# A change to a kernel

A Trainium2 kernel in Tile. Each change is traced through the code before it is run; then its result is given, and at the end why.

## The inputs

From the reference program:

~~~python
D_MODEL = 1024
BATCH = 1
SEQ = 1024
DEPTH = 2
CHUNK = 64
ROPE_THETA = 500000.0
DN_ALPHA = (2 * DEPTH) ** 0.25
DN_BETA = (8 * DEPTH) ** -0.25
LN_EPS = 1e-5
RMS_EPS = 1e-6
A_HEADS = 8
A_HEAD_DIM = 64
A_WIDTH = A_HEADS * A_HEAD_DIM
A_DECAY_RANK = 64
A_ICLR_RANK = 64
A_GN_EPS = 64e-5
B_HEADS = 8
B_HEAD_DIM = 64
B_WIDTH = B_HEADS * B_HEAD_DIM
B_KV_RANK = 128
IDX_HEADS = 8
IDX_DIM = 32
TOPK_MAX = 256
Q_BLOCK = 128
C_HEADS = 4
C_KEY_DIM = 128
C_VAL_DIM = 256
C_KEY_WIDTH = C_HEADS * C_KEY_DIM
C_VAL_WIDTH = C_HEADS * C_VAL_DIM
C_GATE_RANK = 16
C_GATE_NORM = 16.0
A_SHIFT_SIZES = [A_WIDTH, A_WIDTH, A_WIDTH, A_DECAY_RANK, A_ICLR_RANK]
EVEN_REST_SIZES = [A_WIDTH, B_WIDTH, B_KV_RANK, IDX_HEADS * IDX_DIM, IDX_DIM, IDX_HEADS, B_WIDTH]
EVEN_SHIFT = sum(A_SHIFT_SIZES)
EVEN_IN = EVEN_SHIFT + sum(EVEN_REST_SIZES)
EVEN_OUT_IN = A_WIDTH + B_WIDTH
ODD_SIZES = [C_KEY_WIDTH, C_KEY_WIDTH, C_VAL_WIDTH, C_GATE_RANK, C_VAL_WIDTH]
N_ODD = DEPTH // 2
~~~

The reference program's inputs, by name, type and shape:

~~~text
x: float32 [1, 1024, 1024]
positions: int32 [1, 1024]
e_w_in: float32 [1, 1024, 3624]
a_mu: float32 [1, 1664]
a_w0: float32 [1, 512]
a_w2: float32 [1, 64, 512]
a_a0: float32 [1, 512]
a_a2: float32 [1, 64, 512]
a_kk_scale: float32 [1, 512]
a_ka: float32 [1, 512]
a_rk: float32 [1, 8, 64]
a_gn_g: float32 [1, 512]
a_gn_b: float32 [1, 512]
b_kv_norm_g: float32 [1, 128]
b_wuk: float32 [1, 128, 64]
b_wuv: float32 [1, 128, 64]
e_w_out: float32 [1, 1024, 1024]
o_w_in: float32 [1, 1024, 3088]
c_g2: float32 [1, 16, 512]
c_g_bias: float32 [1, 512]
c_norm_g: float32 [1, 256]
o_w_out: float32 [1, 1024, 1024]
ln_g: float32 [2, 1024]
ln_b: float32 [2, 1024]
~~~

## The kernel

This version passes the check below. Parts that the changes do not touch are left out, as marked.

~~~python
import math
from contextlib import ExitStack
import concourse.bass as bass
import concourse.tile as tile
from concourse import mybir
from concourse._compat import with_exitstack
F32 = mybir.dt.float32
F32R = mybir.dt.float32r
BF = mybir.dt.bfloat16
I32 = mybir.dt.int32
I16 = mybir.dt.int16
AF = mybir.ActivationFunctionType
ALU = mybir.AluOpType
AX = mybir.AxisListType
TWO_PI = [6.28125, 0.00193023681640625, 5.070363179981996e-06]
PSUM = bass.MemoryType.PSUM
DRAM = bass.MemoryType.DRAM
P = 128
SEQ = 1024
NT = 8
D = 1024
NK = 8
CH = 64
TOPK = 256
ALPHA = 4 ** 0.25
LN_EPS = 1e-5
RMS_EPS = 1e-6
GN_EPS = 64e-5
BIG = 1e30
FMIN = -3.0e38
C_R, C_K, C_V, C_WA = 0, 512, 1024, 1536
C_GA, C_QB, C_IX, C_GB = 1664, 2176, 2688, 3112
N_IX = 424
O_Q, O_K, O_V, O_GD, O_G = 0, 512, 1024, 2048, 2064
INV = [1.0, 0.1939227432012558, 0.03760603070259094, 0.007292664609849453,
       0.0014142135623842478, 0.00027424818836152554, 5.3182957344688475e-05, 1.0313385246263351e-05]
@with_exitstack
def trunk(ctx: ExitStack, tc: tile.TileContext, x, positions, e_w_in, a_mu, a_w0, a_w2, a_a0, a_a2,
# ... lines 39 to 41 left out
    V, A, G, PE = nc.vector, nc.scalar, nc.gpsimd, nc.tensor
    f32 = lambda ap: ap.bitcast(F32)
    def dump(name, ap):
        if dbg and name in dbg:
            nc.sync.dma_start(dbg[name], ap)
    x2, out2 = x[0], out[0]
    ewi, ewo, owi, owo = e_w_in[0], e_w_out[0], o_w_in[0], o_w_out[0]
    cp = ctx.enter_context(tc.tile_pool(name="cp", bufs=1))
    dram = ctx.enter_context(tc.tile_pool(name="dram", bufs=1, space=DRAM))
    def ct(shape, dt, name):
        return cp.tile(shape, dt, name=name)
# ... lines 53 to 70 left out
    def open_psum(name, dn, **bank):
        if psum:
            psum["ctx"].close()
        es = ExitStack()
        ctx.callback(es.close)
        psum.update(ctx=es, pool=es.enter_context(tc.tile_pool(name=name, bufs=1, space=PSUM)), dn=dn, bank=bank)
    def dtile():
        return psum["pool"].tile([P, 1024], F32, name="dn", tag="dn", bufs=psum["dn"])
    def ptile(tag, bufs=None):
        return psum["pool"].tile([P, 512], F32, name=tag, tag=tag, bufs=psum["bank"].get(tag, 1))
    open_psum("ps0", 2, tr=2, ix=2)
    pp = ptile("tr")
    PE.transpose(pp[:, :P], prow, ident)
    V.tensor_copy(par, pp[:, :48])
# ... lines 85 to 88 left out
    def rsqrt(pool, xin, n, tag):
        y = pool.tile([P, n], F32, name=tag + "y", tag=tag + "y", bufs=2)
        xh = pool.tile([P, n], F32, name=tag + "h", tag=tag + "h", bufs=2)
        u = pool.tile([P, n], F32, name=tag + "u", tag=tag + "u", bufs=2)
        V.tensor_scalar(u.bitcast(I32), xin.bitcast(I32), 1, None, op0=ALU.logical_shift_right)
        V.tensor_scalar(y.bitcast(I32), u.bitcast(I32), -1.0, float(0x5f3759df), op0=ALU.mult, op1=ALU.add)
        V.tensor_scalar(xh, xin, -0.5, None, op0=ALU.mult)
        for _ in range(4):
            V.tensor_mul(u, y, y)
            V.tensor_mul(u, u, xh)
            V.scalar_tensor_tensor(y, u, 1.5, y, op0=ALU.add, op1=ALU.mult)
        return y
    def wload(wr, w, c0, n, k, raws=3, bufs=9, rows=None):
        raw = wr.tile([P, 512], F32, name="wraw", tag="wraw", bufs=raws)[:, :n]
        nc.sync.dma_start(raw, w[k * P:(k + 1) * P, c0:c0 + n] if rows is None else rows)
        hi = wr.tile([P, 512], F32R, name="whi", tag="whi", bufs=bufs)[:, :n]
        lo = wr.tile([P, 512], F32R, name="wlo", tag="wlo", bufs=bufs)[:, :n]
        A.copy(hi, raw)
        G.tensor_sub(lo, raw, f32(hi))
        return hi, lo
    def wblock(wr, w, c0, n):
        return [wload(wr, w, c0, n, k) for k in range(NK)]
    def mm_fm(pst, wb, cs, ah, al, half):
        sl = slice(half * 512, half * 512 + 512)
        for k in range(NK):
            wh, wl = wb[k]
            PE.matmul(pst, wh[:, cs], ah[:, k, sl], start=(k == 0), stop=False)
            PE.matmul(pst, wh[:, cs], al[:, k, sl], start=False, stop=False)
            PE.matmul(pst, wl[:, cs], ah[:, k, sl], start=False, stop=(k == NK - 1))
    def mm_tm(pst, wb, n, ah, al, t):
        sl = slice(t * P, (t + 1) * P)
        for k in range(NK):
            wh, wl = wb[k]
            PE.matmul(pst, ah[:, k, sl], wh, start=(k == 0), stop=False)
            PE.matmul(pst, ah[:, k, sl], wl, start=False, stop=False)
            PE.matmul(pst, al[:, k, sl], wh, start=False, stop=(k == NK - 1))
    def transpose_split(src, ah, al, t, k0=0, nk=NK):
        for q in range(0, nk, 4):
            n = min(4, nk - q)
            pt = ptile("tr")
            for j in range(n):
                PE.transpose(pt[:, j * P:(j + 1) * P], src[:, (q + j) * P:(q + j + 1) * P], ident)
            v3 = pt.rearrange("p (j q) -> p j q", q=P)[:, :n]
            h = ah[:, k0 + q:k0 + q + n, t * P:(t + 1) * P]
            A.copy(h, v3)
            V.tensor_sub(al[:, k0 + q:k0 + q + n, t * P:(t + 1) * P], v3, f32(h))
    d_rkv = dram.tile([3, 4, P, SEQ], F32, name="d_rkv")
    d_gate = dram.tile([8, P, SEQ], F32, name="d_gate")
    d_q = dram.tile([NT, P, 512], F32, name="d_q")
    d_y = dram.tile([8, P, SEQ], F32, name="d_y")
    d_h1 = dram.tile([SEQ, D], F32, name="d_h1")
    def scope():
        es = ExitStack()
        ctx.callback(es.close)
        return es
    wa_ctx = scope()
    dsa_ctx, sc_ctx, big_ctx = scope(), scope(), scope()
    wa = wa_ctx.enter_context(tc.tile_pool(name="wap", bufs=1)).tile([P, SEQ], F32, name="wa")
    dsa = dsa_ctx.enter_context(tc.tile_pool(name="dsa", bufs=1, side="right"))
    scp = sc_ctx.enter_context(tc.tile_pool(name="scp", bufs=1, side="right"))
    big = big_ctx.enter_context(tc.tile_pool(name="big", bufs=1, side="right"))
    wr = big_ctx.enter_context(tc.tile_pool(name="wr", bufs=1, side="right"))
    xh = big.tile([P, NK, SEQ], F32R, name="xh")
    xl = big.tile([P, NK, SEQ], F32R, name="xl")
    KH2 = dsa.tile([P, SEQ], F32R, name="KH2")
    KL2 = dsa.tile([P, SEQ], F32R, name="KL2")
    v_tm = dsa.tile([P, NT, CH], F32, name="v_tm")
    wi_s = dsa.tile([P, NT, 8], F32, name="wi_s")
# ... lines 157 to 160 left out
    sc = scp.tile([P, tot], F32, name="sc")
    bias_s = dsa.tile([P, tot], BF, name="bias_s")
    with tc.tile_pool(name="t0", bufs=2) as t0_p:
        for t in range(NT):
            xt = t0_p.tile([P, D], F32, name="xt")
            (nc.sync if t % 2 else nc.scalar).dma_start(xt, x2[t * P:(t + 1) * P, :])
            transpose_split(xt, xh, xl, t)
    t1_ctx = scope()
    t1 = t1_ctx.enter_context(tc.tile_pool(name="t1", bufs=1))
    cs = ct([P, NT, 8], F32, "cs")
# ... lines 171 to 179 left out
    MAGIC = 12582912.0
    V.tensor_scalar(rn_t, ang, 1.0 / (2 * math.pi), MAGIC, op0=ALU.mult, op1=ALU.add)
    V.tensor_scalar(rn_t, rn_t, MAGIC, None, op0=ALU.subtract)
# ... lines 183 to 188 left out
    A.activation(sn, ang, AF.Sin)
    A.activation(cs, ang, AF.Sin, scale=0.5)
    V.tensor_mul(cs, cs, cs)
    V.tensor_scalar(cs, cs, -2.0, 1.0, op0=ALU.mult, op1=ALU.add)
    def rope(X, nt, nh, half, t0, step):
        sh = [P, nt, nh, half]
        c = cs[:, t0:t0 + nt, None, ::step].to_broadcast(sh)
        s = sn[:, t0:t0 + nt, None, ::step].to_broadcast(sh)
        x1, x2_ = X[:, :, :, 0:half], X[:, :, :, half:2 * half]
        m = [t1.tile([P, 256], F32, name=f"rp{i}", tag=f"rp{i}")[:, :nt * nh * half].rearrange(
            "p (t h f) -> p t h f", t=nt, h=nh) for i in range(4)]
# ... lines 200 to 208 left out
    ixt = t1.tile([P, NT, N_IX], F32, name="ixt")
    wb = wblock(wr, ewi, C_IX, N_IX)
    ssq = ct([P, NT], F32, "ssq")
    sq_scr = t1.tile([P, P], F32, name="sq_scr", tag="cn", bufs=2)
    for t in range(NT):
        pt = dtile()
        mm_tm(pt[:, :N_IX], wb, N_IX, xh, xl, t)
        A.copy(ixt[:, t, :], pt[:, :N_IX])
        A.activation(sq_scr, ixt[:, t, 0:P], AF.Square, accum_out=ssq[:, t:t + 1])
    V.tensor_scalar(ssq, ssq, 1.0 / P, RMS_EPS, op0=ALU.mult, op1=ALU.add)
    rs8 = rsqrt(cp, ssq, NT, "rsq8")
    ktm = t1.tile([P, NT, CH], F32, name="ktm")
    for t0 in (0, 4):
        pk = ptile("ix")
        for t in range(t0, t0 + 4):
            cn = t1.tile([P, P], F32, name="cn", tag="cn", bufs=2)
            V.tensor_scalar(cn, ixt[:, t, 0:P], rs8[:, t:t + 1], None, op0=ALU.mult)
            pt = ptile("tr")
            PE.transpose(pt[:, :P], cn, ident)
            cT = t1.tile([P, P], F32, name="cT", tag="cT", bufs=2)
            A.activation(cT, pt[:, :P], AF.Copy, scale=par[:, KVG:KVG + 1])
            PE.matmul(pk[:, (t - t0) * P:(t - t0 + 1) * P], cT, wkv, start=True, stop=True)
        pk3 = pk.rearrange("p (t q) -> p t q", q=P)
# ... lines 232 to 234 left out
    k4 = [t1.tile([P, SEQ], F32R, name=f"k4{z}", tag="sp4", bufs=2).rearrange("p (t a d) -> p t a d", a=2, d=CH)
# ... lines 236 to 239 left out
    for z, dst in ((0, KH2), (1, KL2)):
        for t0 in (0, 4):
            pt = ptile("tr")
            for t in range(t0, t0 + 4):
                PE.transpose(pt[:, (t - t0) * P:(t - t0 + 1) * P], f32(k4[z][:, t].rearrange("p a d -> p (a d)")), ident)
# ... lines 245 to 248 left out
    kiT = t1.tile([P, SEQ], F32R, name="kiT")
    ki4 = t1.tile([P, SEQ], F32R, name="ki4", tag="sp4", bufs=2).rearrange("p (t a b d) -> p t a b d", a=2, b=2, d=32)
# ... lines 251 to 253 left out
    for t0 in (0, 4):
        pt = ptile("tr")
        for t in range(t0, t0 + 4):
            PE.transpose(pt[:, (t - t0) * P:(t - t0 + 1) * P], f32(ki4[:, t].rearrange("p a b d -> p (a b d)")), ident)
        A.copy(kiT[:, t0 * P:(t0 + 4) * P], pt)
    wb = wblock(wr, ewi, C_QB, 512)
    for t0 in (0, 4):
        q4 = t1.tile([P, 4, 512], F32, name="q4", tag="q4")
        for t in range(4):
            pt = dtile()
            mm_tm(pt[:, :512], wb, 512, xh, xl, t0 + t)
            A.copy(q4[:, t, :], pt[:, :512])
        rope(q4.rearrange("p t (h d) -> p t h d", d=CH), 4, 8, 8, t0, 1)
        nc.sync.dma_start(d_q[t0:t0 + 4].rearrange("t p c -> p t c"), q4)
    def index_queries(t):
        qiT = t1.tile([P, 8, P], F32R, name="qiT", tag="qiT", bufs=2)
        qs = t1.tile([P, SEQ], F32R, name="qs", tag="sp4", bufs=2).rearrange("p (h a b d) -> p h a b d", a=2, b=2, d=32)
        qb = ixt[:, t, P:P + 256].rearrange("p (h d) -> p h d", d=32)[:, :, None, :].to_broadcast([P, 8, 2, 32])
        A.copy(qs[:, :, 0], qb)
        V.tensor_sub(qs[:, :, 1], qb, f32(qs[:, :, 0]))
        for h0 in (0, 4):
            pt = ptile("tr")
            for h in range(h0, h0 + 4):
                PE.transpose(pt[:, (h - h0) * P:(h - h0 + 1) * P], f32(qs[:, h].rearrange("p a b d -> p (a b d)")), ident)
            A.copy(qiT[:, h0:h0 + 4, :], pt.rearrange("p (h q) -> p h q", q=P))
        return qiT
    def banks(n):
        return [(0, n)] if n <= 512 else [(0, 512), (512, n)]
    for i in range(2, NT):
        n = P * (i + 1)
        acc = sc[:, soff[i]:soff[i] + n]
        qiT = index_queries(i)
        for a, b in banks(n):
            for h in range(8):
                pt = ptile("ix")[:, :b - a]
                PE.matmul(pt, qiT[:, h, :], kiT[:, a:b], start=True, stop=True)
                r = t1.tile([P, 512], F32, name="rl", tag="rl", bufs=3)[:, :b - a]
# ... lines 291 to 296 left out
        V.memset(acc[0:CH, n - CH:n], FMIN)
    dump("sc", sc)
    dump("v_tm", v_tm.rearrange("p t c -> p (t c)"))
    t1_ctx.close()
    if stop == "idx":
        return
    t2_ctx = scope()
    t2 = t2_ctx.enter_context(tc.tile_pool(name="t2", bufs=1))
    def shift_out(dst, pt, f):
        A.activation(dst, pt, AF.Copy, scale=drv[:, OMU + f:OMU + f + 1])
        V.scalar_tensor_tensor(dst[:, 1:SEQ], pt[:, 0:SEQ - 1], par[:, MU + f:MU + f + 1], dst[:, 1:SEQ],
                               op0=ALU.mult, op1=ALU.add)
    for n, c0 in enumerate((C_WA, C_R, C_K, C_V)):
        wb = wblock(wr, ewi, c0, P if n == 0 else 512)
        for j in range(1 if n == 0 else 4):
            pt = dtile()
            for half in range(2):
                mm_fm(pt[:, half * 512:half * 512 + 512], wb, slice(j * P, (j + 1) * P), xh, xl, half)
            if n == 0:
                shift_out(wa, pt, 12)
                A.activation(wa[0:CH, :], wa[0:CH, :], AF.Tanh)
            else:
                o = t2.tile([P, SEQ], F32, name="sh", tag="sh", bufs=2)
                shift_out(o, pt, (n - 1) * 4 + j)
                nc.sync.dma_start(d_rkv[n - 1, j], o)
    for g, c0 in enumerate((C_GA, C_GB)):
        wb = wblock(wr, ewi, c0, 512)
        for j in range(4):
            pt = dtile()
            for half in range(2):
                mm_fm(pt[:, half * 512:half * 512 + 512], wb, slice(j * P, (j + 1) * P), xh, xl, half)
            th = t2.tile([P, SEQ], F32, name="th", tag="th", bufs=2)
            A.activation(th, pt, AF.Tanh, scale=0.5)
            o = t2.tile([P, SEQ], F32, name="sh", tag="sh", bufs=2)
            V.scalar_tensor_tensor(o, th, 1.0, pt, op0=ALU.add, op1=ALU.mult)
            nc.sync.dma_start(d_gate[g * 4 + j], o)
    NI = NT - 2
    AT = (6, 7)
    ND = NI - len(AT)
    th_ctx = scope()
    th = th_ctx.enter_context(tc.tile_pool(name="thr", bufs=1))
    junk = th.tile([P, SEQ], BF, name="junk")
    ajunk = th.tile([P, SEQ], BF, name="ajunk")
    khi = th.tile([P, tot], I16, name="khi")
    klo = th.tile([P, tot], I16, name="klo")
    cnt = th.tile([P, NI], F32, name="cnt")
    step = th.tile([P, NI], F32, name="step")
    Hc = th.tile([P, NI], F32, name="Hc")
    Lc = th.tile([P, NI], F32, name="Lc")
    nH = th.tile([P, NI], F32, name="nH")
    def rng(i):
        return slice(soff[i], soff[i] + P * (i + 1))
    for i in range(2, NT):
        n = P * (i + 1)
        xs = sc[:, rng(i)].bitcast(I32)
        m = th.tile([P, SEQ], I32, name="km", tag="km", bufs=2)[:, :n]
        V.tensor_scalar(m, xs, 31, 1, op0=ALU.arith_shift_right, op1=ALU.logical_shift_right)
        V.scalar_tensor_tensor(m, m, 0x8000, xs, op0=ALU.bitwise_xor, op1=ALU.bitwise_xor)
# ... lines 355 to 357 left out
    def search(data, c):
        V.memset(c[:, 0:ND], 0.0)
        V.memset(c[:, ND:], 0.5)
        for b in range(15, -1, -1):
            bit, dn = float(1 << b), float(1 << b >> 1)
            for i in range(2, NT):
                x, z = data[:, rng(i)], i - 2
                n = P * (i + 1)
                if i not in AT:
                    V.tensor_scalar(junk[:, :n], x, c[:, z:z + 1], None, op0=ALU.is_ge, op1=ALU.add,
                                    accum_out=cnt[:, z:z + 1])
            lo = slice(0, ND)
            V.tensor_scalar(step[:, lo], cnt[:, lo], float(TOPK), -bit, op0=ALU.is_lt, op1=ALU.mult)
            V.scalar_tensor_tensor(c[:, lo], step[:, lo], dn, c[:, lo], op0=ALU.add, op1=ALU.add)
            for i in AT:
                x, z = data[:, rng(i)], i - 2
                n = P * (i + 1)
                A.activation(ajunk[:, :n], x, AF.Sign, bias=c[:, z:z + 1], accum_out=cnt[:, z:z + 1])
                zz = slice(z, z + 1)
                V.tensor_scalar(step[:, zz], cnt[:, zz], float(2 * TOPK - n), bit, op0=ALU.is_lt, op1=ALU.mult)
                V.scalar_tensor_tensor(c[:, zz], step[:, zz], -dn, c[:, zz], op0=ALU.add, op1=ALU.add)
# ... lines 379 to 381 left out
    for i in range(2, NT):
        n = P * (i + 1)
        d = th.tile([P, SEQ], F32, name="kd", tag="km", bufs=2)[:, :n]
        A.activation(d, khi[:, rng(i)], AF.Identity, scale=131072.0, bias=nH[:, i - 2:i - 1])
        V.tensor_add(d, d, klo[:, rng(i)])
        V.tensor_scalar(klo[:, rng(i)], d, -32768.0, 32767.0, op0=ALU.max, op1=ALU.min)
    search(klo, Lc)
    V.tensor_scalar(Lc, Lc, 32768.0, None, op0=ALU.add)
    cand = th.tile([P, NI], F32, name="cand")
    ci = cand.bitcast(I32)
    Hi = th.tile([P, NI], I32, name="Hi")
    Li = th.tile([P, NI], I32, name="Li")
    V.tensor_copy(Hi, Hc)
    V.tensor_copy(Li, Lc)
    V.scalar_tensor_tensor(Hi, Hi, 16, Li, op0=ALU.logical_shift_left, op1=ALU.bitwise_or)
    V.tensor_scalar(Li, Hi, 31, 1, op0=ALU.arith_shift_right, op1=ALU.logical_shift_right)
    V.tensor_tensor(ci, Hi, Li, op=ALU.bitwise_xor)
    dump("thr", cand)
    need = th.tile([P, NI], F32, name="need")
    for i in range(2, NT):
        n = P * (i + 1)
        xs = sc[:, rng(i)]
        v1 = cand[:, i - 2:i - 1]
        V.tensor_scalar(junk[:, :n], xs, v1, None, op0=ALU.is_gt, op1=ALU.add, accum_out=cnt[:, i - 2:i - 1])
        V.tensor_scalar(need[:, i - 2:i - 1], cnt[:, i - 2:i - 1], -1.0, float(TOPK), op0=ALU.mult, op1=ALU.add)
        eq = th.tile([P, SEQ], F32, name="eq", tag="km", bufs=2)[:, :n]
        pre = th.tile([P, SEQ], F32, name="pre", tag="pre")[:, :n]
        V.tensor_scalar(eq, xs, v1, None, op0=ALU.is_equal)
        V.tensor_tensor_scan(pre, eq, eq, 0.0, op0=ALU.add, op1=ALU.max)
        V.scalar_tensor_tensor(eq, pre, need[:, i - 2:i - 1], eq, op0=ALU.is_le, op1=ALU.mult)
        V.scalar_tensor_tensor(xs, xs, v1, eq, op0=ALU.is_gt, op1=ALU.add)
        V.tensor_scalar(bias_s[:, rng(i)], xs, 1.0, BIG, op0=ALU.subtract, op1=ALU.mult)
    th_ctx.close()
    t2_ctx.close()
    dump("wa", wa)
    big_ctx.close()
    sc_ctx.close()
    if stop == "thr":
        dsa_ctx.close()
        return
    open_psum("ps1", 0, qk=3, tr=2)
    rw_ctx = scope()
    rw = rw_ctx.enter_context(tc.tile_pool(name="rw", bufs=1))
    at_ctx = scope()
    at = at_ctx.enter_context(tc.tile_pool(name="at", bufs=1, side="right"))
    cmask = at.tile([P, 256], BF, name="cmask")
    V.memset(cmask, 0.0)
    V.memset(cmask[0:CH, 192:256], -BIG)
    def attention(i):
        n = P * (i + 1)
        qs = at.tile([P, 8, 2, CH], F32R, name="aqs", tag="aqs")
        qt = at.tile([P, 512], F32, name="qt", tag="qt", bufs=2)
        nc.sync.dma_start(qt, d_q[i])
        q3 = qt.rearrange("p (h d) -> p h d", d=CH)
        A.copy(qs[:, :, 0], q3)
        V.tensor_sub(qs[:, :, 1], q3, f32(qs[:, :, 0]))
        qT = at.tile([P, 8, P], F32R, name="qT", tag="qT")
        for h0 in (0, 4):
            pt = ptile("qk")
            for h in range(h0, h0 + 4):
                PE.transpose(pt[:, (h - h0) * P:(h - h0 + 1) * P], f32(qs[:, h].rearrange("p a d -> p (a d)")), ident)
            A.copy(qT[:, h0:h0 + 4, :], pt.rearrange("p (h q) -> p h q", q=P))
        bias = cmask[:, 256 - n:] if i < 2 else bias_s[:, soff[i]:soff[i] + n]
        mx = at.tile([P, 8, 2], F32, name="mx", tag="mx", bufs=2)
        nm = at.tile([P, 8], F32, name="nm", tag="nm", bufs=2)
        rsum = at.tile([P, 8], F32, name="rsum", tag="rsum", bufs=2)
        po = ptile("po")
        def logits(h):
            s = at.tile([P, SEQ], F32, name="s", tag="s", bufs=3)[:, :n]
            for z, (a, b) in enumerate(banks(n)):
                pt = ptile("qk")[:, :b - a]
                PE.matmul(pt, qT[:, h, :], KH2[:, a:b], start=True, stop=False)
                PE.matmul(pt, qT[:, h, :], KL2[:, a:b], start=False, stop=True)
                V.tensor_tensor_reduce(s[:, a:b], pt, bias[:, a:b], 0.125, -3e38, op0=ALU.add, op1=ALU.max,
                                       accum_out=mx[:, h, z:z + 1])
            V.tensor_scalar(nm[:, h:h + 1], mx[:, h, 0:1], mx[:, h, z:z + 1], -1.0, op0=ALU.max, op1=ALU.mult)
            A.activation(s, s, AF.Exp, bias=nm[:, h:h + 1], accum_out=rsum[:, h:h + 1])
            return s
        nxt = logits(0)
        for h in range(8):
            s = nxt
            if h < 7:
                nxt = logits(h + 1)
            for k0 in range(0, i + 1, 4):
                kn = min(4, i + 1 - k0)
                pt = ptile("qk")
                for kt in range(k0, k0 + kn):
                    PE.transpose(pt[:, (kt - k0) * P:(kt - k0 + 1) * P], s[:, kt * P:(kt + 1) * P], ident)
                pT = at.tile([P, 512], F32, name="pT", tag="pT", bufs=2)
                A.copy(pT[:, :kn * P], pt[:, :kn * P])
                for kt in range(k0, k0 + kn):
                    PE.matmul(po[:, h * CH:(h + 1) * CH], pT[:, (kt - k0) * P:(kt - k0 + 1) * P], v_tm[:, kt, :],
                              start=(kt == 0), stop=(kt == i))
            if h % 4 == 3:
                yield
        rinv = at.tile([P, 8], F32, name="rinv", tag="rinv", bufs=2)
        V.reciprocal(rinv, rsum)
        V.tensor_scalar(rinv, rinv, 0.5, None, op0=ALU.mult)
        o = at.tile([P, 8, CH], F32, name="o", tag="o")
        V.tensor_mul(o, po.rearrange("p (h d) -> p h d", d=CH), rinv[:, :, None].to_broadcast([P, 8, CH]))
        g = at.tile([P, 4, P], F32, name="g", tag="g")
        nc.sync.dma_start(g, d_gate[4:8, :, i * P:(i + 1) * P].rearrange("j p t -> p j t"))
        pt = ptile("qk")
        for j in range(4):
            PE.transpose(pt[:, j * P:(j + 1) * P], o[:, 2 * j:2 * j + 2].rearrange("p h d -> p (h d)"), ident)
        V.tensor_mul(g, pt.rearrange("p (j q) -> p j q", q=P), g)
        nc.sync.dma_start(d_y[4:8, :, i * P:(i + 1) * P].rearrange("j p t -> p j t"), g)
    def rt(shape, name, bufs=1, dt=F32, tag=None):
        return rw.tile(shape, dt, name=name, tag=tag or name, bufs=bufs)
    HB = 32
    w2a2 = rt([P, 512], "w2a2")
    nc.sync.dma_start(w2a2[0:CH, :], a_w2[0])
    nc.sync.dma_start(w2a2[CH:, :], a_a2[0])
    bones = rt([P, P], "bones")
    V.memset(bones, 0.0)
    V.memset(bones[0:CH, 0:CH], 1.0)
    V.memset(bones[CH:, CH:], 1.0)
    bsel = rt([P, 2], "bsel")
    V.memset(bsel, 0.0)
    V.memset(bsel[0:CH, 0:1], 0.5)
    V.memset(bsel[CH:, 1:2], 0.5)
    m0 = rt([P, 8, 65], "m0")
    V.memset(m0, 1.0)
    V.memset(m0[:, :, 0:1], 0.0)
    GM = rt([P, P], "GM")
    G.memset(GM, 1.0)
    for z in range(2):
        hz = GM[z * CH:(z + 1) * CH]
        G.affine_select(hz[:, 0:CH], hz[:, 0:CH], pattern=[[1, CH]], compare_op=ALU.is_gt, fill=0.0, base=0,
# ... lines 511 to 516 left out
    V.tensor_scalar(zi, zi, 5, None, op0=ALU.logical_shift_right)
    V.tensor_copy(zf, zi)
    XI = rt([P, 8, HB], "XI")
    G.iota(XI, pattern=[[-4, 8], [1, HB]], base=0, channel_multiplier=0, allow_small_or_imprecise_dtypes=True)
    V.tensor_scalar(XI, XI, zf, -1.0, op0=ALU.is_equal, op1=ALU.mult)
    d_m = [dram.tile([2, 2, 8, HB, HB], F32, name=f"d_m{z}") for z in range(2)]
    d_t = [dram.tile([2, 2, 8, HB, HB], F32, name=f"d_t{z}") for z in range(2)]
# ... lines 524 to 533 left out
    RUV = {}
    def ruv(c):
        if c not in RUV:
            RUV[c] = rt([P, 4, 2, CH], "RUV", 7)
        return RUV[c]
    state = {"S": rt([P, 4, CH], "S_old", 2)}
    V.memset(state["S"], 0.0)
# ... lines 541 to 543 left out
    DEC = -math.exp(-0.5) * 0.5
    RS = [slice(0, CH), slice(CH, P)]
    U_, Y_ = {}, {}
    def prep_a(u):
# ... lines 548 to 557 left out
        def fm(name, tag):
            return rt([P, 4, P], name, 1, tag=tag)
        c8 = lambda a: a.rearrange("p j (c t) -> p (j c) t", t=CH)
        flat = lambda a: a.rearrange("p u t -> p (u t)")
        thw, tha = fm("thw", "f0"), fm("tha", "f1")
        for th, row, bc in ((thw, 0, HW0), (tha, CH, HA0)):
            pt = ptile("tr")
            for j in range(4):
                PE.matmul(pt[:, j * P:(j + 1) * P], w2a2[row:row + CH, j * P:(j + 1) * P],
                          wa[row:row + CH, T0:T0 + P], start=True, stop=True)
            for j in range(4):
                A.activation(th[:, j], pt[:, j * P:(j + 1) * P], AF.Tanh, scale=0.5, bias=drv[:, bc + j:bc + j + 1])
        ld = rt([P, 8, 65], "ld")
        V.memset(ld[:, :, 0:1], 0.0)
        V.tensor_scalar(ld[:, :, 1:65], c8(thw), DEC, DEC, op0=ALU.mult, op1=ALU.add)
        V.tensor_tensor_scan(flat(ld), flat(m0), flat(ld), 0.0, op0=ALU.mult, op1=ALU.add)
        E = rt([P, 8, 65], "E")
# ... lines 575 to 577 left out
        Ei = c8(fm("Ei", "f0"))
        A.activation(Ei, ld[:, :, 1:65], AF.Exp, scale=-1.0)
        kk = fm("kk", "f2")
        for j in range(4):
            A.activation(kk[:, j], k_[:, j], AF.Square, scale=par[:, KKS + j:KKS + j + 1])
        pt = ptile("tr")
        PE.matmul(pt, bones, flat(kk), start=True, stop=True)
        rn = fm("rn", "f3")
        V.tensor_scalar(flat(rn), pt, 1e-24, None, op0=ALU.max)
        A.activation(rn, rn, AF.Ln)
        A.activation(rn, rn, AF.Exp, scale=-0.5)
        for j in range(4):
            V.scalar_tensor_tensor(kk[:, j], k_[:, j], par[:, KKS + j:KKS + j + 1], rn[:, j], op0=ALU.mult, op1=ALU.mult)
        AR = rt([P, 8, P], "AR")
        BK = rt([P, 8, 192], "BK")
# ... lines 593 to 598 left out
        V.tensor_scalar(tha, tha, 0.5, 0.5, op0=ALU.mult, op1=ALU.add)
# ... lines 600 to 606 left out
        for w in range(3):
            c = u * 2 + w
            pt = ptile("tr")
            p3 = pt.rearrange("p (j s d) -> p j s d", s=2, d=CH)
            if w < 2:
# ... lines 612 to 619 left out
            if w == 1:
                pb = ptile("tr")
                for j in range(4):
                    PE.matmul(pb[:, 2 * j:2 * j + 2], rkk[:, j, :], bsel, start=True, stop=True)
                bon = rt([P, 8], "bon", 2)
                A.copy(bon, pb[:, 0:8])
                BV = rt([P, 8, CH], "BV", 3)
                V.tensor_mul(BV, p3.rearrange("p j s d -> p (j s) d"), bon[:, :, None].to_broadcast([P, 8, CH]))
        ST1, MRB, BKT = [], [], []
        MAB = rt([P, 8, CH], "MAB", 2)
        MABv = MAB.rearrange("p (j c) t -> p j c t", c=2)
        for cc in range(2):
# ... lines 632 to 635 left out
            for s in range(2):
                b_, k2_ = RS[s], RS[1 - s]
                pt = ptile("tr")
                for j in range(4):
                    PE.matmul(pt[:, j * P:(j + 1) * P], BK[b_, j * 2 + cc, s * CH:s * CH + P], AR[b_, j * 2 + cc, :],
# ... lines 641 to 645 left out
                A.copy(ST1[cc][b_, :, s, :], AR[b_, cc::2, :])
                pt = ptile("tr")
                for j in range(4):
                    PE.transpose(pt[:, j * CH:(j + 1) * CH], BK[b_, j * 2 + cc, s * CH:s * CH + P], ident[b_, b_])
# ... lines 650 to 656 left out
    def prep_b(u):
        ST1, MRB, BKT, PCs, BV, MAB = U_[u]
        dm, dt_ = d_m[u % 2], d_t[u % 2]
        Mt = rt([P, HB, HB], "Mt")
        for z in range(4):
            nc.sync.dma_start(Mt[z * HB:(z + 1) * HB].rearrange("l p t -> l (p t)"), dm.rearrange("b s u p t -> (b s u) (p t)"))
        Xt = rt([P, 8, HB], "Xt")
        V.tensor_copy(Xt, XI)
        tmp = rt([P, 8 * HB], "itmp")
        for jj in range(HB - 1):
            m, n = jj // 4 + 1, HB - 1 - jj
            sh = [P, m, n]
            tv = tmp[:, :m * n].rearrange("p (m n) -> p m n", n=n)
            V.tensor_mul(tv, Mt[:, jj, None, jj + 1:].to_broadcast(sh), Xt[:, 0:m, jj:jj + 1].to_broadcast(sh))
            V.tensor_sub(Xt[:, 0:m, jj + 1:], Xt[:, 0:m, jj + 1:], tv)
        TT = TTb[u % 2]
        dv = dt_.rearrange("b s u (m z) t -> z (b s u) m t", z=4)
        for z in range(4):
            nc.sync.dma_start(dv[z], Xt[z * HB:(z + 1) * HB])
        for b in range(2):
            for s in range(2):
                nc.sync.dma_start(TT[s * CH + b * HB:s * CH + (b + 1) * HB, :, b * HB:(b + 1) * HB],
                                  dt_[b, s].rearrange("u p t -> p u t"))
        U_[u] = (ST1, MRB, BKT, TT, PCs, BV, MAB)
    def prep_c(u):
        TT, MAB = U_[u][3], U_[u][6]
        Tn = rt([P, 8, HB], "Tn")
        V.transpose(Tn, TT[:, :, 0:HB])
        pt = ptile("zu")
        pv = pt.rearrange("p (u t) -> p u t", t=HB)[:, 0:8]
        Gs = rt([P, 8, HB], "Gs")
        for s in range(2):
            a_, b_ = slice(s * CH, s * CH + HB), slice(s * CH + HB, s * CH + CH)
            for v in range(8):
                PE.matmul(pv[b_, v, :], MAB[a_, v, HB:], Tn[a_, v, :], start=True, stop=True)
        for s in range(2):
            b_ = slice(s * CH + HB, s * CH + CH)
            A.copy(Gs[b_], pv[b_])
        pt = ptile("zu")
        pv = pt.rearrange("p (u t) -> p u t", t=HB)[:, 0:8]
        for s in range(2):
            a_, b_ = slice(s * CH, s * CH + HB), slice(s * CH + HB, s * CH + CH)
            for v in range(8):
                PE.matmul(pv[a_, v, :], Gs[b_, v, :], TT[b_, v, HB:], start=True, stop=True)
        for s in range(2):
            a_ = slice(s * CH, s * CH + HB)
            A.copy(TT[a_, :, HB:], pv[a_])
    def chain(u):
        ST1, MRB, BKT, TT, PCs, BV, MAB = U_.pop(u)
        yps = ptile("yps").rearrange("p (u d) -> p u d", d=CH)
        for cc in range(2):
            c = u * 2 + cc
            R = ruv(c)
# ... lines 710 to 737 left out
            if c < 15:
                PC = PCs[:, cc::2, None].to_broadcast([P, 4, CH])
# ... lines 740 to 748 left out
        V.tensor_reduce(mean, yps, axis=AX.X, op=ALU.add)
# ... lines 750 to 755 left out
        V.tensor_reduce(var, ysq, axis=AX.X, op=ALU.add)
        V.tensor_scalar(var, var, 1.0 / CH, GN_EPS, op0=ALU.mult, op1=ALU.add)
        rs = rsqrt(rw, var, 8, "gn")
        V.tensor_mul(yc, yc, rs[:, :, None].to_broadcast([P, 8, CH]))
        Y_[u] = (yc, BV)
    def finish(u):
        t = u
        yc, BV = Y_.pop(u)
        p1, p2 = ptile("tr"), ptile("tr")
        for j in range(4):
            PE.transpose(p1[:, j * P:(j + 1) * P], yc[:, 2 * j:2 * j + 2].rearrange("p h d -> p (h d)"), ident)
        yf = rt([P, 4, P], "yf", 1)
        for j in range(4):
            A.activation(yf[:, j], p1[:, j * P:(j + 1) * P], AF.Identity, scale=gnp[:, j:j + 1], bias=gnp[:, 4 + j:5 + j])
        for j in range(4):
            PE.transpose(p2[:, j * P:(j + 1) * P], BV[:, 2 * j:2 * j + 2].rearrange("p h d -> p (h d)"), ident)
        V.tensor_add(yf, yf, p2.rearrange("p (j t) -> p j t", t=P))
        g = rt([P, 4, P], "gA", 1)
        nc.sync.dma_start(g, d_gate[0:4, :, t * P:(t + 1) * P].rearrange("j p t -> p j t"))
        V.tensor_mul(yf, yf, g)
        nc.sync.dma_start(d_y[0:4, :, t * P:(t + 1) * P].rearrange("j p t -> p j t"), yf)
    def attn_all():
        for i in range(NT):
            yield from attention(i)
            yield
    ag = attn_all()
    left = 8 * 3
    AS = 4
    def attn_step(n):
        for _ in range(n):
            next(ag, None)
    prep_a(0)
    prep_b(0)
    prep_a(1)
    prep_c(0)
    for u in range(NT):
        chain(u)
        if u + 1 < NT:
            prep_b(u + 1)
        if u + 2 < NT:
            prep_a(u + 2)
        finish(u)
        attn_step(AS)
        if u + 1 < NT:
            prep_c(u + 1)
    for _ in ag:
        pass
    rw_ctx.close()
    at_ctx.close()
    dsa_ctx.close()
    if dbg and "y" in dbg:
        nc.sync.dma_start(dbg["y"], d_y)
    if stop in ("att", "rwkv"):
        return
    def row_bcast(ap):
        return bass.AP(tensor=ap.tensor, offset=ap.offset, ap=[[0, P], [1, D]])
    def load_wout(pool, rp, w, scale):
        wh = pool.tile([P, NK, D], F32R, name="woh")
        wl = pool.tile([P, NK, D], F32R, name="wol")
        for k in range(NK):
            for c in (0, 512):
                raw = rp.tile([P, 512], F32, name="oraw", tag="oraw", bufs=3)
                nc.sync.dma_start(raw, w[k * P:(k + 1) * P, c:c + 512])
                h, l = wh[:, k, c:c + 512], wl[:, k, c:c + 512]
                if scale is not None:
                    G.tensor_scalar(raw, raw, scale(k), None, op0=ALU.mult)
                A.copy(h, raw)
                G.tensor_sub(l, raw, f32(h))
        return wh, wl
    def out_proj(yh, yl, wh, wl):
        pt = dtile()
        for c in (0, 512):
            o = pt[:, c:c + 512]
            for k in range(NK):
                PE.matmul(o, yh[:, k, :], wh[:, k, c:c + 512], start=(k == 0), stop=False)
                PE.matmul(o, yh[:, k, :], wl[:, k, c:c + 512], start=False, stop=False)
                PE.matmul(o, yl[:, k, :], wh[:, k, c:c + 512], start=False, stop=(k == NK - 1))
        return pt
    def layer_norm(pool, pt, res, gb):
        z = pool.tile([P, D], F32, name="z", tag="z", bufs=2)
        V.scalar_tensor_tensor(z, res, ALPHA, pt, op0=ALU.mult, op1=ALU.add)
        stt = pool.tile([P, 2, 6], F32, name="bst", tag="bst", bufs=2)
        for c in range(2):
            V.bn_stats(stt[:, c, :], z[:, c * 512:(c + 1) * 512])
        mv = pool.tile([P, 2], F32, name="mv", tag="mv", bufs=2)
        V.bn_aggr(mv, stt.rearrange("p a b -> p (a b)"))
        ve = pool.tile([P, 1], F32, name="ve", tag="ve", bufs=2)
# ... lines 843 to 846 left out
        G.tensor_add(z, z, gb[1])
        return z
    open_psum("ps2", 2, tr=2)
    h_ctx = scope()
    hp = h_ctx.enter_context(tc.tile_pool(name="hp", bufs=1))
    hh = hp.tile([P, NK, SEQ], F32R, name="hh")
    hl = hp.tile([P, NK, SEQ], F32R, name="hl")
    o_ctx = scope()
    op = o_ctx.enter_context(tc.tile_pool(name="op", bufs=1))
    def ln_params(pool, i):
        gb = [pool.tile([P, D], F32, name=f"ln{z}") for z in range(2)]
        nc.scalar.dma_start(gb[0], row_bcast(ln_g[i]))
        nc.scalar.dma_start(gb[1], row_bcast(ln_b[i]))
        return gb
    gb = ln_params(op, 0)
    wh, wl = load_wout(op, op, ewo, None)
    for t in range(NT):
        ts = slice(t * P, (t + 1) * P)
        yh = op.tile([P, NK, P], F32R, name="yh", tag="yh", bufs=1)
        yl = op.tile([P, NK, P], F32R, name="yl", tag="yl", bufs=1)
        yt = op.tile([P, NK, P], F32, name="yt", tag="yt", bufs=2)
# ... lines 868 to 870 left out
        xr = op.tile([P, D], F32, name="xr", tag="xr", bufs=2)
        nc.scalar.dma_start(xr, x2[ts, :])
        pt = out_proj(yh, yl, wh, wl)
        z = layer_norm(op, pt, xr, gb)
        nc.sync.dma_start(d_h1[ts, :], z)
        transpose_split(z, hh, hl, t)
    o_ctx.close()
    if dbg and "h1" in dbg:
        nc.sync.dma_start(dbg["h1"], d_h1)
    if stop == "l0":
        return
    g_ctx = scope()
    gp = g_ctx.enter_context(tc.tile_pool(name="gp", bufs=1, side="right"))
    qg = gp.tile([P, 4, SEQ], F32, name="qg")
    kg = gp.tile([P, 4, SEQ], F32, name="kg")
    vg = gp.tile([P, NT, D], F32, name="vg")
    dl = gp.tile([P, 4, NT, 2], F32, name="dl")
    w1_ctx = scope()
    wr = w1_ctx.enter_context(tc.tile_pool(name="wr1", bufs=1, side="right"))
    l_ctx = scope()
    lp = l_ctx.enter_context(tc.tile_pool(name="lp", bufs=1, side="right"))
    wg = [wload(wr, owi, O_GD, 16, k) for k in range(NK)]
    pt = dtile()
    for half in range(2):
        mm_fm(pt[0:16, half * 512:half * 512 + 512], wg, slice(0, 16), hh, hl, half)
    gdT = lp.tile([16, SEQ], F32, name="gdT")
    A.copy(gdT, pt[0:16, :])
    g2 = lp.tile([16, 512], F32, name="g2")
    nc.scalar.dma_start(g2, c_g2[0])
    m1 = lp.tile([P, SEQ], F32, name="m1")
# ... lines 901 to 903 left out
    for h in range(4):
        pt = dtile()
        for half in range(2):
            PE.matmul(pt[:, half * 512:half * 512 + 512], g2[:, h * P:(h + 1) * P], gdT[:, half * 512:half * 512 + 512],
                      start=True, stop=True)
        bc = par[:, GBI + h:GBI + h + 1]
        A.activation(eb[:, h], pt, AF.Abs, bias=bc)
        V.tensor_scalar(la[:, h], pt, bc, 0.0, op0=ALU.add, op1=ALU.min)
    for h in range(4):
        A.activation(eb[:, h], eb[:, h], AF.Exp, scale=-1.0)
    for h in range(4):
        A.activation(eb[:, h], eb[:, h], AF.Ln, bias=1.0)
    for h in range(4):
# ... lines 917 to 921 left out
        V.tensor_sub(b4[:, :, 0, :], b4[:, :, 0, :], dl[:, h, :, 0:1].to_broadcast([P, NT, CH]))
        A.activation(la[:, h], b, AF.Exp, scale=1.0 / 16)
        A.activation(b, b, AF.Exp, scale=-1.0 / 16)
    dlf = dl.rearrange("p h t c -> p (h t c)")
    A.activation(dlf, dlf, AF.Exp, scale=1.0 / 16)
    for z, (c0, dst, ex) in enumerate(((O_Q, qg, la), (O_K, kg, eb))):
        wb = wblock(wr, owi, c0, 512)
        for j in range(4):
            pt = dtile()
            for half in range(2):
                mm_fm(pt[:, half * 512:half * 512 + 512], wb, slice(j * P, (j + 1) * P), hh, hl, half)
            V.scalar_tensor_tensor(dst[:, j], pt, float(P ** -0.5) if z == 0 else 1.0, ex[:, j], op0=ALU.mult, op1=ALU.mult)
    for c in (0, 512):
        wb = wblock(wr, owi, O_V + c, 512)
        for t in range(NT):
            pt = dtile()
            mm_tm(pt[:, 0:512], wb, 512, hh, hl, t)
            A.copy(vg[:, t, c:c + 512], pt[:, 0:512])
    l_ctx.close()
    t3_ctx = scope()
    t3 = t3_ctx.enter_context(tc.tile_pool(name="t3", bufs=1, side="right"))
    for g in range(2):
        wb = wblock(wr, owi, O_G + 512 * g, 512)
        for j in range(4):
            pt = dtile()
            for half in range(2):
                mm_fm(pt[:, half * 512:half * 512 + 512], wb, slice(j * P, (j + 1) * P), hh, hl, half)
            th = t3.tile([P, SEQ], F32, name="th3", tag="th3", bufs=2)
            A.activation(th, pt, AF.Tanh, scale=0.5)
            o = t3.tile([P, SEQ], F32, name="sg3", tag="sg3", bufs=2)
            V.scalar_tensor_tensor(o, th, 1.0, pt, op0=ALU.add, op1=ALU.mult)
            nc.sync.dma_start(d_gate[g * 4 + j], o)
    t3_ctx.close()
    w1_ctx.close()
    h_ctx.close()
    open_psum("ps3", 2, tr=2)
    ga_ctx = scope()
    ga = ga_ctx.enter_context(tc.tile_pool(name="ga", bufs=1))
    gb = ln_params(ga, 1)
    cngh = ga.tile([P, 2], F32, name="cngh")
    V.tensor_scalar(cngh, par[:, CNG:CNG + 2], 0.5, None, op0=ALU.mult)
    wh, wl = load_wout(ga, ga, owo, lambda k: cngh[:, k % 2:k % 2 + 1])
    tri = ga.tile([P, 4, P], I32, name="tri")
    trf = ga.tile([P, 4, P], F32, name="trf")
# ... lines 966 to 969 left out
    for z in range(2):
        a_ = ga.tile([P, 4, P], F32, name=f"att{z}")
        V.memset(a_, 0.0)
        att_b.append(a_)
    dd = ga.tile([P, 4, NT], F32, name="dd")
    V.tensor_mul(dd[:, :, 0:NT - 1], dl[:, :, 0:NT - 1, 1], dl[:, :, 1:NT, 0])
    Sg = None
    for t in range(NT):
        ts = slice(t * P, (t + 1) * P)
        pa = ptile("att")
        for h in range(4):
            PE.matmul(pa[:, h * P:(h + 1) * P], kg[:, h, ts], qg[:, h, ts], start=True, stop=True)
        aT = att_b[t % 2]
        V.copy_predicated(aT, tri, pa.rearrange("p (h t) -> p h t", t=P))
        po = dtile()
        for h in range(4):
            o = po[:, h * 256:(h + 1) * 256]
# ... lines 987 to 989 left out
        if t < NT - 1:
            ptr = ptile("tr")
            for h in range(4):
                PE.transpose(ptr[:, h * P:(h + 1) * P], kg[:, h, ts], ident)
            kT = ga.tile([P, 4, P], F32, name="kT", tag="kT", bufs=2)
            A.copy(kT, ptr.rearrange("p (h d) -> p h d", d=P))
            pk = dtile()
            for h in range(4):
                PE.matmul(pk[:, h * 256:(h + 1) * 256], kT[:, h, :], vg[:, t, h * 256:(h + 1) * 256], start=True, stop=True)
            Sn = ga.tile([P, 4, 256], F32, name="Sg", tag="Sg", bufs=2)
            pk3 = pk.rearrange("p (h d) -> p h d", d=256)
            if t == 0:
                for h in range(4):
                    A.activation(Sn[:, h], pk3[:, h], AF.Copy, scale=dd[:, h, t:t + 1])
            else:
                V.tensor_add(Sn, pk3, Sg)
                for h in range(4):
                    A.activation(Sn[:, h], Sn[:, h], AF.Copy, scale=dd[:, h, t:t + 1])
            Sg = Sn
        ssg = ga.tile([P, 4], F32, name="ssg", tag="ssg", bufs=2)
        y = ga.tile([P, D], F32, name="yg", tag="yg", bufs=1)
# ... lines 1011 to 1016 left out
        g = ga.tile([P, NK, P], F32, name="gg", tag="gg", bufs=2)
        nc.sync.dma_start(g, d_gate[:, :, ts].rearrange("j p t -> p j t"))
        yh = ga.tile([P, NK, P], F32R, name="yh3", tag="yh3", bufs=1)
        yl = ga.tile([P, NK, P], F32R, name="yl3", tag="yl3", bufs=1)
        for q in range(2):
            ptr = ptile("tr")
            for j in range(4):
                PE.transpose(ptr[:, j * P:(j + 1) * P], y[:, (q * 4 + j) * P:(q * 4 + j + 1) * P], ident)
# ... lines 1025 to 1028 left out
        hr = ga.tile([P, D], F32, name="hr", tag="hr", bufs=1)
        nc.scalar.dma_start(hr, d_h1[ts, :])
        pt = out_proj(yh, yl, wh, wl)
        z = layer_norm(ga, pt, hr, gb)
        nc.sync.dma_start(out2[ts, :], z)
    ga_ctx.close()
    g_ctx.close()
_INS = ['x', 'positions', 'e_w_in', 'a_mu', 'a_w0', 'a_w2', 'a_a0', 'a_a2', 'a_kk_scale', 'a_ka', 'a_rk', 'a_gn_g',
        'a_gn_b', 'b_kv_norm_g', 'b_wuk', 'b_wuv', 'e_w_out', 'o_w_in', 'c_g2', 'c_g_bias', 'c_norm_g', 'o_w_out',
        'ln_g', 'ln_b']
def kernel(**inputs):
    import numpy as _np
    import concourse.bacc as _bacc
    from concourse.bass_utils import run_bass_kernel_spmd as _run
    nc = _bacc.Bacc("TRN2", target_bir_lowering=False, num_devices=1)
    arrays, args = {}, []
    for name in _INS:
        a = _np.ascontiguousarray(inputs[name])
        arrays[f"in_{name}_dram"] = a
        args.append(nc.dram_tensor(f"in_{name}_dram", a.shape, mybir.dt.from_np(a.dtype), kind="ExternalInput").ap())
    args.append(nc.dram_tensor("out_0_dram", (1, SEQ, D), F32, kind="ExternalOutput").ap())
    with tile.TileContext(nc, schedule_with_timeline_sim=True) as tc:
        trunk(tc, *args)
    r = _run(nc, [arrays], core_ids=[0])
    return r.results[0]["out_0_dram"]
~~~

## The check

Each version is built for the chip and then run in the instruction-level simulator with its race detector on. The run must end, and the outputs must be finite and agree with the reference within bounds. A version can fail by a data race, a semaphore race, a deadlock, NaN or inf, wrong values, a read of memory that it has not written, or a refusal by the build. The simulator fills memory that was never written with NaN and refuses most reads of bytes that still belong to an earlier tile. Tile gives a tile its slot at its first write; tiles of one tag take their slots in the order in which the code first writes them, while other ready work may be reordered; a deadlock over slots is found when the kernel is built.

## Change 1, to the kernel above

~~~diff
--- before.py
+++ after.py
@@ -319,17 +319,6 @@
                 o = t2.tile([P, SEQ], F32, name="sh", tag="sh", bufs=2)
                 shift_out(o, pt, (n - 1) * 4 + j)
                 nc.sync.dma_start(d_rkv[n - 1, j], o)
-    for g, c0 in enumerate((C_GA, C_GB)):
-        wb = wblock(wr, ewi, c0, 512)
-        for j in range(4):
-            pt = dtile()
-            for half in range(2):
-                mm_fm(pt[:, half * 512:half * 512 + 512], wb, slice(j * P, (j + 1) * P), xh, xl, half)
-            th = t2.tile([P, SEQ], F32, name="th", tag="th", bufs=2)
-            A.activation(th, pt, AF.Tanh, scale=0.5)
-            o = t2.tile([P, SEQ], F32, name="sh", tag="sh", bufs=2)
-            V.scalar_tensor_tensor(o, th, 1.0, pt, op0=ALU.add, op1=ALU.mult)
-            nc.sync.dma_start(d_gate[g * 4 + j], o)
     NI = NT - 2
     AT = (6, 7)
     ND = NI - len(AT)
@@ -412,18 +401,9 @@
         V.scalar_tensor_tensor(xs, xs, v1, eq, op0=ALU.is_gt, op1=ALU.add)
         V.tensor_scalar(bias_s[:, rng(i)], xs, 1.0, BIG, op0=ALU.subtract, op1=ALU.mult)
     th_ctx.close()
-    t2_ctx.close()
-    dump("wa", wa)
-    big_ctx.close()
-    sc_ctx.close()
-    if stop == "thr":
-        dsa_ctx.close()
-        return
-    open_psum("ps1", 0, qk=3, tr=2)
-    rw_ctx = scope()
-    rw = rw_ctx.enter_context(tc.tile_pool(name="rw", bufs=1))
+    open_psum("psA", 2, qk=3)
     at_ctx = scope()
-    at = at_ctx.enter_context(tc.tile_pool(name="at", bufs=1, side="right"))
+    at = at_ctx.enter_context(tc.tile_pool(name="at", bufs=1))
     cmask = at.tile([P, 256], BF, name="cmask")
     V.memset(cmask, 0.0)
     V.memset(cmask[0:CH, 192:256], -BIG)
@@ -486,6 +466,33 @@
             PE.transpose(pt[:, j * P:(j + 1) * P], o[:, 2 * j:2 * j + 2].rearrange("p h d -> p (h d)"), ident)
         V.tensor_mul(g, pt.rearrange("p (j q) -> p j q", q=P), g)
         nc.sync.dma_start(d_y[4:8, :, i * P:(i + 1) * P].rearrange("j p t -> p j t"), g)
+    HP = 600
+    for g, c0 in ((1, C_GB), (0, C_GA)):
+        wb = wblock(wr, ewi, c0, 512)
+        for j in range(4):
+            pt = dtile()
+            for half in range(2):
+                mm_fm(pt[:, half * 512:half * 512 + 512], wb, slice(j * P, (j + 1) * P), xh, xl, half)
+            th = t2.tile([P, SEQ], F32, name="th", tag="th", bufs=2)
+            A.activation(th, pt, AF.Tanh, scale=0.5)
+            o = t2.tile([P, SEQ], F32, name="sh", tag="sh", bufs=2)
+            V.scalar_tensor_tensor(o, th, 1.0, pt, op0=ALU.add, op1=ALU.mult)
+            nc.sync.dma_start(d_gate[g * 4 + j], o)
+    with tc.high_priority(offset=HP):
+        for i in range(NT):
+            for _ in attention(i):
+                pass
+    at_ctx.close()
+    t2_ctx.close()
+    dump("wa", wa)
+    big_ctx.close()
+    sc_ctx.close()
+    dsa_ctx.close()
+    if stop == "thr":
+        return
+    open_psum("ps1", 0, tr=3)
+    rw_ctx = scope()
+    rw = rw_ctx.enter_context(tc.tile_pool(name="rw", bufs=1))
     def rt(shape, name, bufs=1, dt=F32, tag=None):
         return rw.tile(shape, dt, name=name, tag=tag or name, bufs=bufs)
     HB = 32
@@ -774,16 +781,6 @@
         nc.sync.dma_start(g, d_gate[0:4, :, t * P:(t + 1) * P].rearrange("j p t -> p j t"))
         V.tensor_mul(yf, yf, g)
         nc.sync.dma_start(d_y[0:4, :, t * P:(t + 1) * P].rearrange("j p t -> p j t"), yf)
-    def attn_all():
-        for i in range(NT):
-            yield from attention(i)
-            yield
-    ag = attn_all()
-    left = 8 * 3
-    AS = 4
-    def attn_step(n):
-        for _ in range(n):
-            next(ag, None)
     prep_a(0)
     prep_b(0)
     prep_a(1)
@@ -795,14 +792,9 @@
         if u + 2 < NT:
             prep_a(u + 2)
         finish(u)
-        attn_step(AS)
         if u + 1 < NT:
             prep_c(u + 1)
-    for _ in ag:
-        pass
     rw_ctx.close()
-    at_ctx.close()
-    dsa_ctx.close()
     if dbg and "y" in dbg:
         nc.sync.dma_start(dbg["y"], d_y)
     if stop in ("att", "rwkv"):
~~~

### Trace

1. Hunks in order.
 - Hunk 1 removes the gate projection loop over `(C_GA, C_GB)`: `wr` weight slots, the `dn` PSUM tag, the `t2` tags `th` and `sh`, and stores to `d_gate[0:8]`.
 - Hunk 2 removes the closes of `t2`, `big`, `sc`. It opens PSUM as `psA` with `dn=2, qk=3` and moves pool `at` from the right side to the left. `rw` is no longer opened here.
 - Hunk 3 re-adds the gate loop in order `(1, C_GB), (0, C_GA)`, runs all `attention(i)` under `tc.high_priority(offset=HP)`, closes `at, t2, big, sc, dsa`, opens `ps1` with `tr=3`, then opens `rw`.
 - Hunks 4 and 5 remove the attention generator, `attn_step` and the late closes.

2. PSUM banks. In `psA`, `dtile` is `[P, 1024]` F32, 4096 bytes, so 2 banks each and 4 banks for two buffers. `qk` takes 3. `po = ptile("po")` falls to `bank.get(tag, 1)`, 1 bank. The total is 4 + 3 + 1 = 8, exactly the 8 banks of 2 KiB. Does attention or the gate loop use another tag? `attention` prints only `qk` and `po`; the gate loop prints only `dtile()`. No ninth bank is asked for.

3. PSUM of the new `ps1`: `tr=3`, `zu` 1, `yps` 1, 5 banks. The old `ps1` held `qk` 3, `po` 1, `tr` 2, `zu` 1, `yps` 1, which is already 8, so no further tag could have fitted in the left-out lines of `chain` or `prep_a`. If a left-out line borrowed `qk` or `po`, it would get one bank each, still at most 7. Space holds. The three `tr` slots are at least the old two, and `finish`, which holds `p1, p2` together, has enough.

4. SBUF during the new overlap. The right side holds, per partition:
 - `dsa`: 4096 + 4096 + 2048 + 256 + 8448 = 18944, with `tot` = 128·(3+…+8) = 4224.
 - `sc`: 16896. `xh, xl`: 65536. `wr`: 21·2048 = 43008.

 These were all live during the `t1` phase too. The left side above `cp` and `wa` now holds `t2` and `at`. `t2` is `sh` 8192 + `th` 8192 = 16384. `at` is 512 + 4096 (`aqs`) + 4096 (`qt`) + 4096 (`qT`) + 12288 (`s`) + 4096 (`pT`) + 2048 (`o`) + 2048 (`g`) + about 320 = 33600. Together that is 49984.

5. Is 49984 within a peak that already fits? The printed tiles of `t1`, over the same right side, are: `ixt` 13568, `cn` 1024, `ktm` 2048, `cT` 1024, `sp4` 8192, `kiT` 4096, `q4` 8192, `qiT` 8192, `rl` 6144, `rp0..3` 4096, together 56576. That exceeds 49984 by more than 6 KiB, and `t1` sits on the same `cp` and `wa`. `cp` gains nothing printed afterwards. So the build has room. For `rw`, the right side is now empty, where `dsa` and `at` stood before.

6. Pool nesting. Left side: `wap`, `t2`, then `th_ctx` opened and closed, then `at`. It closes `at`, then `t2`, and opens `rw` above `wap`. Right side: opened `dsa, scp, big, wr`, closed `big_ctx` (both), `sc_ctx`, `dsa_ctx`. Each side closes last-in first-out.

7. Names. `th` was the threshold pool; the moved loop rebinds it to a tile. Does anything use the pool afterwards? `th_ctx.close()` has run, and `search` is called only before it (its printed lines use `junk`, `ajunk`, `cnt`, `step`; part is left out). `prep_a` binds its own `th`. `xh`, `xl`, `wr`, `wb`, `t2` are live at the moved loop because their closes moved below it. `left`, `AS`, `ag` have no remaining printed reader.

8. `d_gate` order. Attention reads `d_gate[4:8, :, i*P:(i+1)*P]`. The moved loop with `g=1` writes `d_gate[4..7]`, and `c0 = C_GB` matches the old index `g=1`. These stores precede attention in the code, so the load is a read after write that Tile tracks. `g=0` writes rows 0–3, which `finish` reads much later. Raising the priority of attention cannot drop a dependency: the `g` load still needs the four stores. The Trainium skill says placing two DMAs on one queue does not order them, and the completion semaphore must be waited on; Tile emits that wait, as no manual synchronisation appears here.

9. Does high priority produce a cycle over slots? Gate code uses `wraw/whi/wlo`, `dn`, `th`, `sh`. Attention uses only `at` tags, `qk` and `po`. No tag is shared, and the gate loop reads nothing attention writes. The dependency runs one way, from gate to attention, so waiting attention cannot block a gate tile. `wblock` takes 8 of 9 `whi` slots; the second block takes the ninth and then these, k by k, each after its last use in the first block, as the remaining `wb` loops do.

10. Slots inside attention, for i=0: `n`=128, `banks` gives one tile per head. For i=7: `n`=1024, two `qk` tiles per `logits`, each released by its `tensor_tensor_reduce` before later reuse. `s` has 3 slots and at most 2 are live (`s`, `nxt`). `po` has one; head h's group starts at `kt == 0` and ends at `kt == i` before head h+1's `start`, so clearing the bank's written bits destroys only finished groups' bits, not data. `po` for i+1 waits for the `V.tensor_mul(o, po...)` of i. No circle.

11. Can attention run ahead of the threshold phase and touch stale bytes? `bias_s` is written by the last threshold line and read for i≥2, a tracked dependency; `sc` was its only source. For i=0 and 1, `cmask` is written by normal-priority memsets before use. `mx[:, h, 0:1]` with z=0 reads only column 0, which is written. The `at` addresses overlap the old `th` tiles, so a tile waits for those releases. Lifting instructions by 600 across a pool boundary, with `th` tiles such as `cand` and `pre` first written late, depends on how the builder orders pools. No printed line makes a cycle out of it.

12. Engine legality. The moved lines keep their operands: `A.activation(th, pt, AF.Tanh)` and `V.scalar_tensor_tensor(o, th, 1.0, pt, ...)` have one PSUM input and SBUF outputs. No GpSimd operand is in PSUM; `G.tensor_sub` in `wload` reads SBUF. `generator` exhaustion by `for _ in attention(i): pass` runs the tail after the last `yield`, so `d_y[4:8]` gets all eight slices, and the output projection runs later. Values match the earlier arithmetic.

13. Weighing. PSUM fills exactly 8 banks, SBUF stays under the `t1` peak, and pools close in order. The riskiest new access is attention's early load of `d_gate[4:8]`, closed by the `nc.sync.dma_start(d_gate[g * 4 + j], o)` of the `g=1` pass placed first. The residue is the priority lift over the reused `th` and `ps0` memory, where a build-time slot deadlock would be the likeliest surprise. The forecast is a pass.

Verdict before the run: it passes the check (chance of passing: 83 in 100).

### Result

The version passed the check.

## Why change 1 passed

A near version produced NaN or inf:

~~~text
NonfiniteError: d_gate_89 has 65536 nan elements, 100%
~~~

From that version to this one:

~~~diff
--- before.py
+++ after.py
@@ -467,16 +467,8 @@
         V.tensor_mul(g, pt.rearrange("p (j q) -> p j q", q=P), g)
         nc.sync.dma_start(d_y[4:8, :, i * P:(i + 1) * P].rearrange("j p t -> p j t"), g)
-    def attn_all():
-        for i in range(NT):
-            yield from attention(i)
-            yield
-    ag = attn_all()
-    def attn_step(n):
-        for _ in range(n):
-            next(ag, None)
+    HP = 600
     for g, c0 in ((1, C_GB), (0, C_GA)):
         wb = wblock(wr, ewi, c0, 512)
         for j in range(4):
-            attn_step(3)
             pt = dtile()
             for half in range(2):
@@ -487,6 +479,8 @@
             V.scalar_tensor_tensor(o, th, 1.0, pt, op0=ALU.add, op1=ALU.mult)
             nc.sync.dma_start(d_gate[g * 4 + j], o)
-    for _ in ag:
-        pass
+    with tc.high_priority(offset=HP):
+        for i in range(NT):
+            for _ in attention(i):
+                pass
     at_ctx.close()
     t2_ctx.close()
~~~

The place most easily broken is the load in `attention(i)`, `nc.sync.dma_start(g, d_gate[4:8, :, i * P:(i + 1) * P]...)`. It needs all four stores `nc.sync.dma_start(d_gate[g * 4 + j], o)` of the `g=1` pass. In the passing version the whole gate loop stands before `for _ in attention(i)`, so each load is recorded as a read after those stores. `tc.high_priority(offset=HP)` changes choice among ready work and drops no recorded dependency.

The near version put `attn_step(3)` at the head of each `j`. Two `next` calls end at the yields for h=3 and h=7; the third runs the tail and stops at the yield in `attn_all`. So three steps issue one whole attention block, and at `g=1, j=0` block 0 loads columns 0 to 127 of `d_gate[4:8]` before any store is written in the code. No earlier writer exists to wait on. That load covers 4·128·128 = 65536 elements, exactly the message's count, at 100% NaN, the fill of unwritten memory. The message names `d_gate_89` but no instruction; the count, the 100% and the code fix block 0 as the reader, because block 1 is issued only after the store of `d_gate[4]` and could not read 100% NaN.

The deciding rule comes from the code and the check's NaN fill: a dependency reaches only to writes earlier in program order. In the original kernel the gate loop also preceded all attention.

The trace in hindsight. The forecast was right. Step 8 decided it: the `d_gate[4..7]` stores "precede attention in the code", so the load is a tracked read after write. The bank count of step 2, 4 + 3 + 1 = 8, and the byte sums of steps 4 and 5, 49984 against 56576, recount correctly. The pass settles step 11's doubt about lifting attention over the threshold phase's memory, and step 9's about slots, for this build only. Steps 3 and 7 rested partly on left-out lines of `chain`, `prep_a` and `search`, and step 11 on pool ordering that it left open. Running the kernel on a chip: not run.

To carry over. When a consumer that reads a DRAM scratch tensor is moved or interleaved with its producer loop, step the generator by hand and check that every row it loads has its store earlier in program order; a priority change afterwards does not alter that dependency.
